# A change to a kernel

A Trainium2 kernel in raw Bass. Each change is traced through the code before it is run; then its result is given, and at the end why.

## The inputs

From the reference program:

~~~python
D_MODEL = 1024
BATCH = 1
SEQ = 512
DEPTH = 1
EPS = 1e-6
D_MIX = D_MODEL
RET_HEADS = 4
RET_DK = 128
RET_DV = 128
RET_WIDTH = RET_HEADS * RET_DV
RET_CHUNK = 128
RET_ROPE_THETA = 10000.0
DIFF_HEADS = 4
DIFF_DH = 64
DIFF_DV = 2 * DIFF_DH
DIFF_WIDTH = DIFF_HEADS * DIFF_DV
Q_BLOCK = 128
ROPE_THETA = 500000.0
ROT_DIM = DIFF_DH // 4
RET_Q = RET_HEADS * RET_DK
RET_K = RET_HEADS * RET_DK
RET_V = RET_HEADS * RET_DV
RET_G = RET_WIDTH
DIFF_Q = DIFF_HEADS * 2 * DIFF_DH
DIFF_K = DIFF_HEADS * 2 * DIFF_DH
DIFF_V = DIFF_HEADS * DIFF_DV
SPLITS = [RET_Q, RET_K, RET_V, RET_G, DIFF_Q, DIFF_K, DIFF_V]
D_IN_PROJ = sum(SPLITS)
N_EXPERTS = 32
TOP_K = 4
D_FF = D_MODEL
SWIGLU_LIMIT = 7.0
SWIGLU_ALPHA = 1.702
MOE_BLOCK = 128
kernel_name = "hybrid_retention_diffattn_moe_encoder"
~~~

The reference program's inputs, by name, type and shape:

~~~text
x: float32 [1, 512, 1024]
positions: int32 [1, 512]
norm1_w: float32 [1, 1024]
w_in: float32 [1, 1024, 3584]
ret_log_decay_fwd: float32 [1, 4]
ret_log_decay_bwd: float32 [1, 4]
ret_norm_w: float32 [1, 512]
q_norm_w: float32 [1, 64]
k_norm_w: float32 [1, 64]
lambda_q1: float32 [1, 64]
lambda_k1: float32 [1, 64]
lambda_q2: float32 [1, 64]
lambda_k2: float32 [1, 64]
diff_norm_w: float32 [1, 128]
w_out: float32 [1, 1024, 1024]
norm2_w: float32 [1, 1024]
w_router: float32 [1, 1024, 32]
b_router: float32 [1, 32]
w1: float32 [1, 32, 1024, 2048]
b1: float32 [1, 32, 2048]
w2: float32 [1, 32, 1024, 1024]
b2: float32 [1, 32, 1024]
~~~

## The kernel

This version passes the check below. Parts that the changes do not touch are left out, as marked.

~~~python
from contextlib import ExitStack
import concourse.bass as bass
from concourse import mybir
import numpy as np
P = 128
D = 1024
T = 512
NB = T // P
KD = D // P
HEADS = 4
DV = 128
DH = 64
ROT = DH // 4
NF8 = ROT // 2
NE = 32
TOPK = 4
W = 512
EPS = 1e-6
LIMIT = 7.0
ALPHA = 1.702
LAMBDA_INIT = 0.2
RING = 12
# ... lines 23 to 28 stand in the diff
ORDER = [0, 3, 5, 4, 1, 2]
FRONT_LOADS = [3, 3, 3, 0, 0, 0]
DIST = 896
PK = {}
_at = 0
for _n, _w in (("n1w", KD), ("n2w", KD), ("retw", HEADS), ("diffw", 1), ("invcol", 1), ("inv8", NF8), ("ldf", HEADS),
# ... lines 35 to 38 left out
GROUPS = [("Qd", 2048), ("Kd", 2560), ("Vd", 3072), ("Vr", 1024), ("G", 1536), ("Qr", 0), ("Kr", 512)]
TWO_PI = 2 * np.pi
C1 = 6.28125
C2 = float(np.float32(np.round((TWO_PI - C1) * 2**17) / 2**17))
# ... lines 43 to 49 stand in the diff
    ctx = ExitStack()
    with ctx:
        def sb(name, shape, dt=f32):
            return ctx.enter_context(nc.sbuf_tensor(name, shape, dt))
        def sem(name):
            return ctx.enter_context(nc.semaphore(name))
        ring = sb("ring", [P, RING, SLOT])
        X = sb("X", [P, NB, D])
# ... lines 58 to 61 left out
        ident = sb("ident", [P, P])
        before = sb("before", [P, P])
# ... lines 64 to 69 left out
        def tiny(*shape):
            n = int(np.prod(shape))
            a = small[:, small_used[0]:small_used[0] + n]
            small_used[0] += n
            if len(shape) == 2:
                a = a.rearrange("p (a b) -> p a b", a=shape[0])
            if len(shape) == 3:
                a = a.rearrange("p (a b c) -> p a b c", a=shape[0], b=shape[1])
            return a
        ssx, msx, rsx = tiny(2 * NB), tiny(2 * NB), tiny(2 * NB)
        ssq, msq, rsq = tiny(2, 32), tiny(2, 32), tiny(2, 32)
        negmax, rowsum, rowinv, lamc = tiny(32), tiny(32), tiny(32), tiny(16)
        sso, mso, rso = tiny(2, 16), tiny(2, 16), tiny(2, 16)
# ... lines 83 to 96 stand in the diff
            if len(split) == 2:
                return a.rearrange("p (a b) -> p a b", a=split[0])
            if len(split) == 3:
                return a.rearrange("p (a b c) -> p a b c", a=split[0], b=split[1])
            return a
# ... lines 102 to 126 left out
        qdT = slots(7, 1, HEADS)
        kdT = slots(8, 1, HEADS)
        vd = slots(9, 1, NB)
        mixT = slots(8, 2, KD)
        vr = slots(10, 1, NB)
# ... lines 132 to 150 stand in the diff
        ring_in = [sem(f"ring_in{s}") for s in range(RING)]
        consts, consts0 = sem("consts"), sem("consts0")
        dve, act_own = sem("dve_chain"), sem("act_chain")
        sq_x, ms_x, sd_x, rs_x, xs_ready, xT_done, hT_ready = (sem(n) for n in (
            "sq_x", "ms_x", "sd_x", "rs_x", "xs_ready", "xT_done", "hT_ready"))
        red_ready, trig_ready, dexp_in, dexp_ready, lam_in, lam_exp = (sem(n) for n in (
            "red_ready", "trig_ready", "dexp_in", "dexp_ready", "lam_in", "lam_exp"))
        proj_done, proj_evac, sq_used, ms_q, sd_q, qk_ready = (sem(n) for n in (
            "proj_done", "proj_evac", "sq_used", "ms_q", "sd_q", "qk_ready"))
        qkT_done, qkT_evac, rot_done, rope_done = (sem(n) for n in ("qkT_done", "qkT_evac", "rot_done", "rope_done"))
        sc_done, max_ready, exp_done, comb_done, aT_done, aT_evac, av_done, o_evac, o_sq = (sem(n) for n in (
            "sc_done", "max_ready", "exp_done", "comb_done", "aT_done", "aT_evac", "av_done", "o_evac", "o_sq"))
        ms_o, sd_o, o_ready, mixT_done, mixT_ready = (sem(n) for n in ("ms_o", "sd_o", "o_ready", "mixT_done", "mixT_ready"))
        sig_g, st_done, std_ready, yv_done, y_evac, y_sq = (sem(n) for n in (
            "sig_g", "st_done", "std_ready", "yv_done", "y_evac", "y_sq"))
        op_done, res_ready, h2_ready, h2T_done, h2T_ready, lg_done, lg_ready = (sem(n) for n in (
            "op_done", "res_ready", "h2_ready", "h2T_done", "h2T_ready", "lg_done", "lg_ready"))
# ... lines 168 to 181 stand in the diff
        def bank(b, a=0, n=W):
            return ps[:, b, a:a + n]
        def wide(b):
            return ps[:, b:b + 2, :]
        def spread(ap, n):
            return ap.unsqueeze(len(ap.shape)).to_broadcast(list(ap.shape) + [n])
# ... lines 188 to 194 left out
        def pair(s):
            return ring[:, s:s + 2, :].rearrange("p s (k n) -> p (s k) n", n=W)
        def over_count(eng):
            return eng.value_load(over_at[0:1, MAX_OVER:MAX_OVER + 1], min_val=0, max_val=MAX_OVER)
        def further(eng, one_pass):
            eng.wait_ge(over_ready, 1)
            n_over = over_count(eng)
            with eng.If(n_over > 0):
                with eng.Fori(0, n_over) as j:
                    at = eng.value_load(over_at[0:1, bass.ds(j, 1)], min_val=0, max_val=MAX_CHUNK * NE - 1)
                    e = eng.value_load(over_e[0:1, bass.ds(j, 1)], min_val=0, max_val=NE - 1)
                    one_pass(j + NE, e, at)
        block = ctx.enter_context(nc.Block())
        @block.sync
        def _(sp):
            for b in range(NB):
                sp.dma_start(X[:, b, :], x_v[b]).then_inc(x_in[b], 16)
            for g, (_, c) in enumerate(GROUPS):
                if g >= 3:
                    sp.wait_ge(proj_done, 4 * (g - 2))
                sp.dma_start(pair(2 * (g % 3)), w_in_v[:, :, c:c + W]).then_inc(ring_in[2 * (g % 3)], 16)
            for n in range(2):
                sp.wait_ge(proj_done, 4 * (5 + n))
                sp.dma_start(pair(2 + 2 * n), w_out_v[:, :, n * W:(n + 1) * W]).then_inc(ring_in[2 + 2 * n], 16)
            def load(e, c):
# ... lines 220 to 223 left out
                sp.dma_start(pair(2 * ORDER[c]), src.rearrange("a p k n -> p (a k) n")).then_inc(ring_in[2 * ORDER[c]], 16)
            for c in range(CHUNKS):
                s = ORDER[c]
                if c == 0:
                    sp.wait_ge(proj_done, 4 * 7)
                if s == 3:
                    sp.wait_ge(mixT_done, NB)
                    sp.wait_ge(sc_done, 2 * NB * HEADS)
                if s == 4:
                    sp.wait_ge(op_done, 2 * NB)
                if s == 5:
                    sp.wait_ge(yv_done, NB * HEADS)
                    sp.wait_ge(o_ready, 2)
                if s == 1:
                    sp.wait_ge(op_done, 2 * NB)
                load(0, c)
            def weights(n, e):
                for c in range(CHUNKS):
                    if c in (0, 2):
                        sp.wait_ge(chunk_used, 2 * n + (c // 2 - 1))
                    elif c < 4:
                        sp.wait_ge(up_done, 4 * n + (c - 3))
                    else:
                        sp.wait_ge(down_done, 2 * n + (c - 5))
                    load(e, c)
# ... lines 249 to 257 stand in the diff
        def _(pool):
            nc.gpsimd.memset(ident[:, :], 0.0).then_inc(consts0, 1)
            nc.gpsimd.memset(before[:, :], 1.0).then_inc(consts0, 1)
            nc.gpsimd.memset(swap[:, :], 0.0).then_inc(consts0, 1)
            nc.gpsimd.memset(ones[:, :], 1.0).then_inc(consts0, 1)
            pool.wait_ge(consts0, 4)
            nc.gpsimd.affine_select(out=ident[:, :], in_=ident[:, :], compare_op=ALU.not_equal, fill=1.0, base=0,
                                    pattern=[[-1, P]], channel_multiplier=1).then_inc(consts, 1)
            nc.gpsimd.affine_select(out=before[:, :], in_=before[:, :], compare_op=ALU.is_gt, fill=0.0, base=0,
                                    pattern=[[1, P]], channel_multiplier=-1).then_inc(consts, 1)
            nc.gpsimd.affine_select(out=swap[:, :], in_=swap[:, :], compare_op=ALU.not_equal, fill=-1.0, base=-DH,
                                    pattern=[[-1, P]], channel_multiplier=1).then_inc(consts0, 1)
            pool.wait_ge(consts0, 5)
            nc.gpsimd.affine_select(out=swap[:, :], in_=swap[:, :], compare_op=ALU.not_equal, fill=1.0, base=DH,
                                    pattern=[[-1, P]], channel_multiplier=1).then_inc(consts, 1)
            nc.gpsimd.iota(iota_s[:, :], pattern=[[1, P]], base=0, channel_multiplier=0,
# ... lines 274 to 281 stand in the diff
                pool.sem_inc(fetches, 1)
# ... lines 283 to 295 stand in the diff
            def link(ins):
                own[0] += 1
                ins.then_inc(act_own, 1)
                act.wait_ge(act_own, own[0])
            act.dma_start(par_sb[:, :], par).then_inc(par_in, 16)
            act.dma_start(pos_sb, pos).then_inc(pos_in, 16)
            act.dma_start(wr_sb[:, :, :], w_router.rearrange("a (k p) e -> p (a k) e", p=P)).then_inc(wr_in, 16)
            for b in range(NB):
                act.wait_ge(x_in[b], 16)
                nc.scalar.activation(sqs, X[:, b, :], ACT.Square, accum_out=ssx[:, b:b + 1]).then_inc(sq_x, 1)
# ... lines 306 to 311 left out
                nc.scalar.activation(xs[:, b % 2, :], X[:, b, :], ACT.Copy, scale=rsx[:, b:b + 1]).then_inc(xs_ready, 1)
# ... lines 313 to 315 left out
            nc.scalar.activation(cs_row[:, :, :], red[:, :, T:NANG], ACT.Sin).then_inc(trig_ready, 1)
# ... lines 317 to 320 left out
            def evac(j):
# ... lines 322 to 325 left out
                if name in ("Qd", "Kd"):
# ... lines 327 to 329 left out
                    nc.scalar.activation(sqs[:, (j % 2) * W:(j % 2 + 1) * W], src, ACT.Square).then_inc(proj_evac, 1)
                elif name in ("Qr", "Kr"):
# ... lines 332 to 334 left out
                    nc.scalar.activation(qsb[:, j % 2, :], src, ACT.Copy,
                                         scale=1.0 if name == "Qr" else P ** -0.5).then_inc(proj_evac, 1)
                else:
                    dst = {"Vd": vd, "Vr": vr, "G": gg}[name]
# ... lines 339 to 347 left out
            for g, dst in enumerate((qdT, kdT)):
                for i in range(NB):
                    act.wait_ge(qkT_done, 4 * g + i + 1)
                    nc.scalar.activation(dst[:, :, i * P:(i + 1) * P],
                                         bank(3 + i).rearrange("p (h t) -> p h t", h=HEADS), ACT.Copy,
                                         scale=DH ** -0.5 if g == 0 else 1.0).then_inc(qkT_evac, 1)
            def a_out(u):
# ... lines 355 to 357 left out
                nc.scalar.activation(aT[:, u % 2, :], bank(7), ACT.Copy).then_inc(aT_evac, 1)
            def o_out(i):
                act.wait_ge(av_done, HEADS * (i + 1))
# ... lines 361 to 363 left out
                nc.scalar.activation(sqs[:, 0:W], bank(2), ACT.Square).then_inc(o_evac, 1)
# ... lines 365 to 383 left out
            for i in range(NB):
                act.wait_ge(yv_done, NB * HEADS)
                if i == 0:
                    act.wait_ge(comb_done, NB * HEADS)
                nc.scalar.activation(yrow[:, i, :], bank(2 + i), ACT.Copy)
                if i >= 2:
                    act.wait_ge(y_sq, i - 1)
                nc.scalar.activation(sqs[:, (i % 2) * W:(i % 2 + 1) * W], bank(2 + i), ACT.Square).then_inc(y_evac, 1)
# ... lines 392 to 398 stand in the diff
                act.wait_ge(sq_x, NB + b + 1)
                act.wait_ge(ms_x, NB + b + 1)
                nc.scalar.activation(msx[:, NB + b:NB + b + 1], msx[:, NB + b:NB + b + 1], ACT.Sqrt).then_inc(sd_x, 1)
                act.wait_ge(rs_x, NB + b + 1)
                nc.scalar.activation(h2[:, b, :], X[:, b, :], ACT.Copy, scale=rsx[:, NB + b:NB + b + 1]).then_inc(h2_ready, 1)
            for b in range(NB):
                act.wait_ge(h2_ready, b + 1)
                act.dma_start(h2_v[b], h2[:, b, :]).then_inc(h2_stored, 16)
            act.wait_ge(ev_in, 1)
            nc.scalar.activation(ev, ev, ACT.Exp).then_inc(ev_ready, 1)
# ... lines 409 to 441 stand in the diff
            own = [0]
            def link(ins):
                own[0] += 1
                ins.then_inc(dve, 1)
                v.wait_ge(dve, own[0])
            TS, TT, STT = nc.vector.tensor_scalar, nc.vector.tensor_tensor, nc.vector.scalar_tensor_tensor
            def norm_x(b, k):
                v.wait_ge(sq_x, k + 1)
                TS(msx[:, k:k + 1], ssx[:, k:k + 1], 1.0 / D, EPS, ALU.mult, ALU.add).then_inc(ms_x, 1)
                v.wait_ge(sd_x, k + 1)
                nc.vector.reciprocal(rsx[:, k:k + 1], msx[:, k:k + 1]).then_inc(rs_x, 1)
            def norm_T(b):
# ... lines 454 to 456 left out
                TT(hT[:, :, b * P:(b + 1) * P], wide(2 * b).rearrange("p s (k t) -> p (s k) t", t=P),
                   spread(pcols("n1w"), P), ALU.mult).then_inc(hT_ready, 1)
# ... lines 459 to 464 left out
            v.wait_ge(consts, 5)
# ... lines 466 to 470 left out
            for s, shift in enumerate((0.0, 0.25)):
# ... lines 472 to 479 left out
                ins = TS(r, r, PI_LOW, -PI_LOW, ALU.min, ALU.max)
                if s:
                    ins.then_inc(red_ready, 1)
                else:
                    link(ins)
            for h in range(HEADS):
                link(TS(dtmp, dist, 0.0, pcols("ldb")[:, h:h + 1], ALU.min, ALU.mult))
                link(TS(decay[:, h, :], dist, 0.0, pcols("ldf")[:, h:h + 1], ALU.max, ALU.mult))
                ins = TT(decay[:, h, :], decay[:, h, :], dtmp, ALU.subtract)
# ... lines 489 to 509 left out
            def qk_rest(g):
# ... lines 511 to 513 left out
                for i in range(NB):
                    cell = r[:, i, :].rearrange("p (a c) -> p a c", a=8)
# ... lines 516 to 545 left out
            def rope(r):
                q = r % 2
                dst = (qrT if r < 4 else krT)[:, r % 4, :]
# ... lines 549 to 598 left out
            for k, half in enumerate((1, 0)):
                for i in range(NB):
                    t = 4 * k + i
                    v.wait_ge(mixT_done, t + 1)
                    src = bank(6 + t % 2).rearrange("p (h t) -> p h t", h=HEADS)
                    dst = mixT[:, 4 * half:4 * half + 4, i * P:(i + 1) * P]
                    if half:
                        TS(dst, src, dw, None, ALU.mult).then_inc(mixT_ready, 1)
                    else:
                        TT(dst, src, spread(pcols("retw"), P), ALU.mult).then_inc(mixT_ready, 1)
            def h2_T(b):
# ... lines 610 to 612 left out
                TT(h2T[:, b % 2, :].rearrange("p (k t) -> p k t", k=KD),
                   wide(4 + 2 * (b % 2)).rearrange("p s (k t) -> p (s k) t", t=P),
                   spread(pcols("n2w"), P), ALU.mult).then_inc(h2T_ready, 1)
            def choose(b):
                v.wait_ge(lg_done, b + 1)
                TT(logits[:, b, :], bank(b, 0, NE), pcols("brt"), ALU.add).then_inc(lg_ready, 1)
# ... lines 619 to 621 left out
            for b in range(NB):
                for s in range(2):
                    w = 2 * b + s
                    v.wait_ge(op_done, w + 1)
                    cell = X[:, b, s * W:(s + 1) * W]
                    TT(cell, bank(w % 4), cell, ALU.add).then_inc(res_ready, 1)
# ... lines 628 to 634 left out
            nc.vector.tensor_copy(topf, idx8[:, :, :]).then_inc(ev_in, 1)
            v.wait_ge(ev_in, 1)
            iota_e = iota_s[:, 0:NE].unsqueeze(1).to_broadcast([P, NB, NE])
            for k in range(TOPK):
                at = topf[:, :, k:k + 1].to_broadcast([P, NB, NE])
                if k == 0:
# ... lines 641 to 666 stand in the diff
                ins = TS(posm[:, c, :, :], eq.rearrange("p b e -> p e b"), -1.0 - CAP * c, None, ALU.add)
                if c == MAX_CHUNK - 1:
                    ins.then_inc(pos_ready, 1)
# ... lines 670 to 687 stand in the diff
                if t >= 2 or not first:
                    v.wait_ge(act_ready, 4 * n + (t - 1))
                TT(ub[:, t % 2, :].rearrange("p (m t) -> p m t", t=CAP), ps[:, t, 0:4 * CAP].rearrange("p (m t) -> p m t", t=CAP),
                   spread(b1_sb[:, bass.ds(e, 1), 4 * t:4 * t + 4].rearrange("p a m -> p (a m)"), CAP), ALU.add
                   ).then_inc(ub_ready, 1)
                glu, lin = ub[:, t % 2, 0:2 * CAP], ub[:, t % 2, 2 * CAP:4 * CAP]
                v.wait_ge(ub_ready, 4 * n + (t + 1))
                TS(glu, glu, LIMIT, None, ALU.min).then_inc(glu_ready, 1)
                TS(lin, lin, LIMIT, -LIMIT, ALU.min, ALU.max).then_inc(lin_ready, 1)
                v.wait_ge(lin_ready, 4 * n + (t + 1))
                STT(lin, lin, 1.0, glu, ALU.add, ALU.mult).then_inc(gl_ready, 1)
                v.wait_ge(gl_ready, 4 * n + (t + 1))
# ... lines 700 to 751 stand in the diff
                link(TS(key, iota_s[:, 0:NE], 1.0 + NE * c, None, ALU.add))
                link(STT(key, bank(1, NB * NE, NE), float(CAP * c), key, ALU.is_gt, ALU.mult))
            keys = over_key.rearrange("p c e -> p (c e)")
# ... lines 755 to 759 left out
            link(TS(over_some, over_top, 0.0, None, ALU.is_gt))
            link(nc.vector.reduce_sum(over_n, over_some, AX.X))
            link(nc.vector.tensor_copy(over_at[:, MAX_OVER:MAX_OVER + 1], over_n))
# ... lines 763 to 789 stand in the diff
            pe.wait_ge(consts, 5)
            for b in range(NB):
                pe.wait_ge(xs_ready, b + 1)
                for k in range(KD):
                    t = TR(bank(2 * b + k // 4, (k % 4) * P, P), xs[:, b % 2, k * P:(k + 1) * P], ident[:, :])
# ... lines 795 to 813 left out
            def rotate(r):
                pe.wait_ge(proj_evac, 20 + r + 1)
                MM(bank(r % 2), swap[:, :], qsb[:, r % 2, :], start=True, stop=True).then_inc(rot_done, 1)
# ... lines 817 to 943 left out
            for b in range(NB):
                for c in range(b + 1):
                    m = MM(bank(1, b * NE, NE), (before if c == b else ones)[:, :], mask[:, c, :],
                           start=c == 0, stop=c == b)
# ... lines 948 to 968 stand in the diff
            def up(n, q, r):
                t, j = divmod(r, 4)
                c = 2 * (t // 2) + j // 2
                if r % 8 == 0:
                    weights(n, c)
                    if r == 0:
                        pe.wait_ge(htE_ready, n + 1)
                if r % 8 == 2:
                    weights(n, c)
                col = (2 * (t % 2) + j % 2) * P
                for k in range(KD):
                    m = MM(bank(t, j * CAP, CAP), pair(2 * ORDER[c])[:, k, col:col + P],
                           htE[:, q, k * CAP:(k + 1) * CAP], start=k == 0, stop=k == KD - 1)
                if j == 3:
# ... lines 983 to 1061 stand in the diff
           w_out, norm2_w, w_router, b_router, w1, b1, w2, b2):
    import concourse.bacc as bacc
    from concourse.bass_utils import run_bass_kernel_spmd as run
    def rows(a):
        return np.broadcast_to(np.asarray(a).reshape(1, -1), (P, np.asarray(a).size))
# ... lines 1067 to 1069 left out
    par = np.concatenate([
        np.asarray(norm1_w).reshape(KD, P).T, np.asarray(norm2_w).reshape(KD, P).T,
        np.asarray(ret_norm_w).reshape(HEADS, P).T, np.asarray(diff_norm_w).reshape(1, P).T,
        np.concatenate([inv_ret, inv_ret]).reshape(P, 1), rows(inv_diff),
        rows(ret_log_decay_fwd), rows(ret_log_decay_bwd), rows(q_norm_w), rows(k_norm_w),
# ... lines 1075 to 1082 stand in the diff
    aps = {n: nc.dram_tensor(f"in_{n}", a.shape, mybir.dt.from_np(a.dtype), kind="ExternalInput").ap()
# ... lines 1084 to 1089 stand in the diff
~~~

## The check

Each version is built for the chip and then run in the instruction-level simulator with its race detector on. The run must end, and the outputs must be finite and agree with the reference within bounds. A version can fail by a data race, a semaphore race, a deadlock, NaN or inf, wrong values, a read of memory that it has not written, or a refusal by the build. The simulator fills memory that was never written with NaN and refuses most reads of bytes that still belong to an earlier tile.

## Change 1, to the kernel above

~~~diff
--- before.py
+++ after.py
@@ -23,6 +23,7 @@
 SLOT = 2048
 CAP = 96
 MAX_CHUNK = -(-T // CAP)
+ASSIGNED = T * TOPK
 MAX_OVER = 24
 CHUNKS = 6
 W1_COLS = [0, D, W, D + W]
@@ -43,7 +44,7 @@
 C3 = float(np.float32(TWO_PI - C1 - C2))
 MAGIC = 1.5 * 2.0**23
 PI_LOW = 3.1415925
-def build_layer(nc, x, w_in, w_out, w_router, w1, b1t, w2, b2t, par, pos, h2_rows, out):
+def build_layer(nc, x, w_in, w_out, w_router, w1, b1t, w2, b2, par, pos, h2_rows, y_rows, out):
     f32, i32, u32 = mybir.dt.float32, mybir.dt.int32, mybir.dt.uint32
     f32r = mybir.dt.float32r
     ALU, ACT, AX = mybir.AluOpType, mybir.ActivationFunctionType, mybir.AxisListType
@@ -83,14 +84,14 @@
         lamt, lam2, neglam, dw = tiny(2), tiny(2), tiny(1), tiny(1)
         top8, topf, ev, gate4, esum = tiny(NB, 8), tiny(NB, 8), tiny(NB, TOPK), tiny(NB, TOPK), tiny(NB)
         idx8 = sb("idx8", [P, NB, 8], u32)
-        gate_y = tiny(1)
-        gate_s = tiny(2)
+        token_row = tiny(NB)
+        place_id, vacant = tiny(1), tiny(1)
         over_top = tiny(MAX_OVER)
         over_n = tiny(1)
         over_some = tiny(MAX_OVER)
         over_at = sb("over_at", [P, MAX_OVER + 1], i32)
         over_e = sb("over_e", [P, MAX_OVER], i32)
-        place_idx = sb("place_idx", [P, 2], u32)
+        place_idx, place_row = sb("place_idx", [P, 2], u32), sb("place_row", [P, 2], u32)
         arena = sb("arena", [P, 15872])
         def cut(at, n, *split):
             a = arena[:, at:at + n]
@@ -132,19 +133,20 @@
         gg = slots(11, 1, NB)
         posm = cut(0, MAX_CHUNK * NE * NB, MAX_CHUNK, NE, NB)
         b1_sb = cut(768, NE * 16, NE, 16)
-        b2_sb = cut(1280, NE * KD, NE, KD)
-        idgate = cut(1536, NE * NB * 2, NE, NB, 2)
+        gatesT = arena[0:NE, 1280:1280 + T]
         logits, mask = cut(1792, NB * NE, NB, NE), cut(1920, NB * NE, NB, NE)
         eq, gts = cut(2048, NB * NE, NB, NE), cut(2176, NB * NE, NB, NE)
-        over_key = cut(2048, (MAX_CHUNK - 1) * NE, MAX_CHUNK - 1, NE)
+        over_key = cut(2304, (MAX_CHUNK - 1) * NE, MAX_CHUNK - 1, NE)
         ub, sg = cut(2304, 8 * CAP, 2, 4 * CAP), cut(3072, 4 * CAP, 2, 2 * CAP)
         actT = cut(3456, KD * CAP, KD, CAP)
-        ybT = cut(6144, KD * CAP, KD, CAP)
-        htE = cut(6912, 2 * KD * CAP, 2, KD * CAP)
-        onehot = cut(8448, NB * CAP, NB, CAP)
+        b2_sb = arena[0:NE, 6144:6144 + D]
+        htE = cut(7168, 2 * KD * CAP, 2, KD * CAP)
+        onehot = cut(8704, NB * CAP, NB, CAP)
+        tokens = cut(10112, NE * NB * 2, NE, NB, 2)
+        choice = cut(2304, NB * NE, NB, NE)
+        yrows = arena[0:CAP, 9088:9088 + D]
         hrow = HT[0:CAP, 0:2 * D].rearrange("p (q d) -> p q d", q=2)
-        cmat = sb("cmat", [CAP, 2, T], f32r)
-        yhi, ylo = sb("yhi", [CAP, D], f32r), sb("ylo", [CAP, D], f32r)
+        chosen = ring.rearrange("p s c -> p (s c)")[:, 0:NB * TOPK * D].rearrange("p (b k d) -> p b k d", b=NB, k=TOPK)
         ps = ctx.enter_context(nc.psum_tensor("ps", [P, 8, W], f32))
         x_in = [sem(f"x_in{b}") for b in range(NB)]
         par_in, pos_in, wr_in, b1_in, b2_in = sem("par_in"), sem("pos_in"), sem("wr_in"), sem("b1_in"), sem("b2_in")
@@ -168,14 +170,18 @@
         ev_in, ev_ready, mask_ready, rank_done, pos_ready, h2_stored = (sem(n) for n in (
             "ev_in", "ev_ready", "mask_ready", "rank_done", "pos_ready", "h2_stored"))
         over_ready = sem("over_ready")
-        b_in, gate_ready, fetches = sem("b_in"), sem("gate_ready"), sem("fetches")
+        b_in, fetches, tokens_ready = sem("b_in"), sem("fetches"), sem("tokens_ready")
+        y_stored = [sem(f"y_stored{q}") for q in range(2)]
+        gts_ready, gT_done, gT_ready, bias_done, bias_added = (sem(n) for n in (
+            "gts_ready", "gT_done", "gT_ready", "bias_done", "bias_added"))
+        all_stored, vacant_ready = sem("all_stored"), sem("vacant_ready")
+        chosen_in = [sem(f"chosen_in{b}") for b in range(NB)]
         row_in = [sem(f"row_in{q}") for q in range(2)]
         (hot_ready, idx_done, idx_ready, hrT_done, htE_ready, up_done, ub_ready, glu_ready, lin_ready, gl_ready,
-         sg_ready, act_ready, chunk_used, down_done, yb_ready, yT_done, yhi_ready, y_ready, ct_done, c_ready, cmb_done,
-         cmb_added, out_done) = (sem(n) for n in (
+         sg_ready, act_ready, chunk_used, down_done, y_ready, sum_ready, out_done) = (sem(n) for n in (
              "hot_ready", "idx_done", "idx_ready", "hrT_done", "htE_ready", "up_done", "ub_ready", "glu_ready",
-             "lin_ready", "gl_ready", "sg_ready", "act_ready", "chunk_used", "down_done", "yb_ready", "yT_done",
-             "yhi_ready", "y_ready", "ct_done", "c_ready", "cmb_done", "cmb_added", "out_done"))
+             "lin_ready", "gl_ready", "sg_ready", "act_ready", "chunk_used", "down_done", "y_ready", "sum_ready",
+             "out_done"))
         def pcols(name):
             a, b = PK[name]
             return par_sb[:, a:b]
@@ -249,9 +255,12 @@
             with sp.Fori(1, NE) as n:
                 weights(n, n)
             further(sp, lambda n, e, at: weights(n, e))
-            n_over = over_count(sp)
-            for b in range(NB):
-                sp.wait_ge(cmb_added, 8 * n_over + (8 * (NE - 1) + 2 * (b + 1)))
+            sp.wait_ge(all_stored, 1)
+            for b in range(NB):
+                sp.dma_start(chosen[:, b, :, :], y_rows[b * P * TOPK:(b + 1) * P * TOPK, :].rearrange(
+                    "(p k) d -> p k d", k=TOPK)).then_inc(chosen_in[b], 16)
+            for b in range(NB):
+                sp.wait_ge(sum_ready, TOPK * (b + 1))
                 sp.dma_start(out_v[b], X[:, b, :]).then_inc(out_done, 16)
             sp.wait_ge(out_done, 16 * NB)
         @block.gpsimd
@@ -274,8 +283,12 @@
                            allow_small_or_imprecise_dtypes=True).then_inc(consts, 1)
             nc.gpsimd.iota(dist, pattern=[[1, DIST]], base=-(T - P), channel_multiplier=-1,
                            allow_small_or_imprecise_dtypes=True).then_inc(consts, 1)
-            pool.wait_ge(yv_done, NB * HEADS)
-            nc.gpsimd.iota(idgate[:, :, :, 0], pattern=[[0, NE], [P, NB]], base=0, channel_multiplier=1,
+            nc.gpsimd.iota(place_id, pattern=[[0, 1]], base=0, channel_multiplier=1,
+                           allow_small_or_imprecise_dtypes=True).then_inc(consts, 1)
+            nc.gpsimd.iota(token_row, pattern=[[TOPK * P, NB]], base=-ASSIGNED, channel_multiplier=TOPK,
+                           allow_small_or_imprecise_dtypes=True).then_inc(consts, 1)
+            pool.wait_ge(mixT_done, 2 * NB)
+            nc.gpsimd.iota(tokens[:, :, :, 0], pattern=[[0, NE], [P, NB]], base=0, channel_multiplier=1,
                            allow_small_or_imprecise_dtypes=True).then_inc(consts, 1)
             def fetch(n, q):
                 pool.wait_ge(idx_ready, n + 1)
@@ -283,13 +296,29 @@
                 nc.gpsimd.indirect_dma_start(hrow[:, q, :], None, h2_rows,
                                              bass.IndirectOffsetOnAxis(ap=place_idx[0:CAP, q:q + 1], axis=0)
                                              ).then_inc(row_in[q], 16)
+            def put(n, q):
+                pool.wait_ge(y_ready, n + 1)
+                pool.sem_inc(fetches, 1)
+                nc.gpsimd.indirect_dma_start(y_rows, bass.IndirectOffsetOnAxis(ap=place_row[0:CAP, q:q + 1], axis=0),
+                                             yrows, None).then_inc(y_stored[q], 16)
             pool.wait_ge(h2_stored, 16 * NB)
             fetch(0, 0)
+            fetch(1, 1)
             with pool.Fori(0, NE // 2 - 1) as i:
-                fetch(2 * i + 1, 1)
+                put(2 * i, 0)
                 fetch(2 * i + 2, 0)
-            fetch(NE - 1, 1)
-            further(pool, lambda n, e, at: fetch(n, 0))
+                put(2 * i + 1, 1)
+                fetch(2 * i + 3, 1)
+            put(NE - 2, 0)
+            put(NE - 1, 1)
+            def over_pass(n, e, at):
+                fetch(n, 0)
+                put(n, 0)
+            further(pool, over_pass)
+            n_over = over_count(pool)
+            pool.wait_ge(y_stored[0], 16 * n_over + 8 * NE)
+            pool.wait_ge(y_stored[1], 8 * NE)
+            pool.sem_inc(all_stored, 1)
         @block.scalar
         def _(act):
             own = [0]
@@ -392,7 +421,7 @@
             act.wait_ge(ms_o, 2)
             nc.scalar.activation(mso[:, 1, :], mso[:, 1, :], ACT.Sqrt).then_inc(sd_o, 1)
             act.dma_start(b1_sb, b1t.rearrange("p (e n) -> p e n", e=NE)).then_inc(b_in, 16)
-            act.dma_start(b2_sb, b2t.rearrange("p (e n) -> p e n", e=NE)).then_inc(b_in, 16)
+            act.dma_start(b2_sb, b2.rearrange("a e d -> (a e) d")).then_inc(b_in, 16)
             for b in range(NB):
                 act.wait_ge(res_ready, 2 * (b + 1))
                 nc.scalar.activation(sqs, X[:, b, :], ACT.Square, accum_out=ssx[:, NB + b:NB + b + 1]).then_inc(sq_x, 1)
@@ -409,33 +438,29 @@
             def gate_sigmoid(n, t):
                 act.wait_ge(glu_ready, 4 * n + (t + 1))
                 nc.scalar.activation(sg[:, t % 2, :], ub[:, t % 2, 0:2 * CAP], ACT.Sigmoid, scale=ALPHA).then_inc(sg_ready, 1)
-            def y_high(n):
-                act.wait_ge(yT_done, n + 1)
-                nc.scalar.activation(yhi[:, :], ps[0:CAP, 6:8, :], ACT.Copy, scale=gate_y[0:CAP, 0:1]
-                                     ).then_inc(yhi_ready, 1)
-            def c_out(n, q):
-                act.wait_ge(ct_done, n + 1)
-                nc.scalar.activation(cmat[:, q, :], ps[0:CAP, 7, :], ACT.Copy).then_inc(c_ready, 1)
-            def expert(n, q, first=False, last=False):
-                gate_sigmoid(n, 0)
-                if not first:
-                    y_high(n - 1)
-                for t in range(1, 4):
-                    gate_sigmoid(n, t)
-                if not last:
-                    c_out(n + 1, 1 - q)
-            c_out(0, 0)
-            expert(0, 0, first=True)
-            with act.Fori(0, NE // 2 - 1) as i:
-                expert(2 * i + 1, 1)
-                expert(2 * i + 2, 0)
-            expert(NE - 1, 1, last=True)
-            y_high(NE - 1)
-            def over_pass(n, e, at):
-                c_out(n, 0)
+            def y_out(n, q, before):
+                act.wait_ge(down_done, 2 * n + 2)
+                if before is not None:
+                    act.wait_ge(y_stored[1 - q], before)
+                nc.scalar.activation(yrows, ps[0:CAP, 4:6, :], ACT.Copy).then_inc(y_ready, 1)
+            def gate_sigmoids(n):
                 for t in range(4):
                     gate_sigmoid(n, t)
-                y_high(n)
+            def over_pass(n, e, at):
+                gate_sigmoids(n)
+                act.wait_ge(y_stored[1], 8 * NE)
+                y_out(n, 1, 16 * n - 8 * NE)
+            act.wait_ge(gT_done, 1)
+            nc.scalar.activation(gatesT, ps[0:NE, 2, :], ACT.Copy).then_inc(gT_ready, 1)
+            gate_sigmoids(0)
+            y_out(0, 0, None)
+            with act.Fori(0, NE // 2 - 1) as i:
+                gate_sigmoids(2 * i + 1)
+                y_out(2 * i + 1, 1, 16 * i + 16)
+                gate_sigmoids(2 * i + 2)
+                y_out(2 * i + 2, 0, 16 * i + 16)
+            gate_sigmoids(NE - 1)
+            y_out(NE - 1, 1, 8 * NE)
             further(act, over_pass)
         @block.vector
         def _(v):
@@ -641,26 +666,19 @@
                     link(TT(mask, iota_e, at, ALU.is_equal))
                 else:
                     link(TT(eq, iota_e, at, ALU.is_equal))
+                    if k == 1:
+                        link(nc.vector.tensor_copy(choice, eq))
+                    else:
+                        link(STT(choice, eq, float(k), choice, ALU.mult, ALU.add))
                     ins = TT(mask, mask, eq, ALU.add)
                     if k == TOPK - 1:
                         ins.then_inc(mask_ready, 1)
                     else:
                         link(ins)
-            v.wait_ge(ev_ready, 1)
-            link(nc.vector.reduce_sum(esum, ev, AX.X))
-            link(nc.vector.reciprocal(esum, esum))
-            link(TT(gate4, ev, spread(esum, TOPK), ALU.mult))
-            for k in range(TOPK):
-                at = topf[:, :, k:k + 1].to_broadcast([P, NB, NE])
-                link(TT(eq, iota_e, at, ALU.is_equal))
-                if k == 0:
-                    link(TT(gts, eq, gate4[:, :, k:k + 1].to_broadcast([P, NB, NE]), ALU.mult))
-                else:
-                    link(TT(eq, eq, gate4[:, :, k:k + 1].to_broadcast([P, NB, NE]), ALU.mult))
-                    link(TT(gts, gts, eq, ALU.add))
-            link(nc.vector.tensor_copy(idgate[:, :, :, 1], gts.rearrange("p b e -> p e b")))
+            v.wait_ge(consts, 8)
+            link(TT(tokens[:, :, :, 1], choice.rearrange("p b e -> p e b"), token_row.unsqueeze(1).to_broadcast([P, NE, NB]),
+                    ALU.add))
             v.wait_ge(rank_done, 1)
-            v.wait_ge(consts, 6)
             link(TS(eq, bank(1, 0, NB * NE).rearrange("p (b e) -> p b e", b=NB), 1.0, None, ALU.add))
             link(TT(eq, eq, mask, ALU.mult))
             for c in range(MAX_CHUNK):
@@ -670,18 +688,40 @@
                 else:
                     link(ins)
             v.wait_ge(pos_ready, 1)
+            v.wait_ge(ev_ready, 1)
+            link(nc.vector.reduce_sum(esum, ev, AX.X))
+            link(nc.vector.reciprocal(esum, esum))
+            link(TT(gate4, ev, spread(esum, TOPK), ALU.mult))
+            def chose(k, out):
+                link(TT(out, iota_e, topf[:, :, k:k + 1].to_broadcast([P, NB, NE]), ALU.is_equal))
+            def all_gates():
+                for k in range(TOPK):
+                    dst = eq if k else gts
+                    chose(k, dst)
+                    link(TT(dst, dst, gate4[:, :, k:k + 1].to_broadcast([P, NB, NE]), ALU.mult))
+                    if k:
+                        ins = TT(gts, gts, eq, ALU.add)
+                        if k == TOPK - 1:
+                            ins.then_inc(gts_ready, 1)
+                        else:
+                            link(ins)
             def hot(n, at):
                 TT(onehot, iota_s[:, 0:CAP].unsqueeze(1).to_broadcast([P, NB, CAP]),
                    spread(posm.rearrange("p c e b -> p (c e) b")[:, bass.ds(at, 1), :].rearrange("p a b -> p (a b)"), CAP), ALU.is_equal
                    ).then_inc(hot_ready, 1)
-            def places(n, q):
+            def places(n, q, stored=None):
                 v.wait_ge(idx_done, n + 1)
-                nc.vector.tensor_copy(place_idx[0:CAP, q:q + 1], ps[0:CAP, 5, 480:481])
-                nc.vector.tensor_copy(gate_s[0:CAP, q:q + 1], ps[0:CAP, 5, 481:482]).then_inc(idx_ready, 1)
+                if stored is not None:
+                    v.wait_ge(y_stored[q], stored)
+                nc.vector.tensor_copy(place_idx[0:CAP, q:q + 1], ps[0:CAP, 6, 0:1])
+                at = ps[0:CAP, 6, 1:2]
+                STT(vacant[0:CAP], at, 0.0, place_id[0:CAP], ALU.is_ge, ALU.mult).then_inc(vacant_ready, 1)
+                v.wait_ge(vacant_ready, n + 1)
+                STT(place_row[0:CAP, q:q + 1], at, float(ASSIGNED), vacant[0:CAP], ALU.add, ALU.add).then_inc(idx_ready, 1)
             def columns(n, q):
                 v.wait_ge(hrT_done, n + 1)
                 TT(htE[:, q, :].rearrange("p (k t) -> p k t", k=KD),
-                   ps[:, 4:6, 0:4 * CAP].rearrange("p s (k t) -> p s k t", t=CAP),
+                   ps[:, 6:8, CAP:5 * CAP].rearrange("p s (k t) -> p s k t", t=CAP),
                    spread(pcols("n2w").rearrange("p (s k) -> p s k", s=2), CAP), ALU.mult).then_inc(htE_ready, 1)
             def swiglu(n, e, t, first=False):
                 v.wait_ge(up_done, 4 * n + (t + 1))
@@ -700,52 +740,20 @@
                 v.wait_ge(sg_ready, 4 * n + (t + 1))
                 TT(actT[:, 2 * t:2 * t + 2, :], lin.rearrange("p (m t) -> p m t", t=CAP),
                    sg[:, t % 2, :].rearrange("p (m t) -> p m t", t=CAP), ALU.mult).then_inc(act_ready, 1)
-            def y_bias(n, e):
-                for s in range(2):
-                    v.wait_ge(down_done, 2 * n + (s + 1))
-                    TT(ybT[:, 4 * s:4 * s + 4, :], ps[:, 4 + s, 0:4 * CAP].rearrange("p (m t) -> p m t", t=CAP),
-                       spread(b2_sb[:, bass.ds(e, 1), 4 * s:4 * s + 4].rearrange("p a m -> p (a m)"), CAP), ALU.add
-                       ).then_inc(yb_ready, 1)
-            def y_gate(n, q):
-                nc.vector.tensor_copy(gate_y[0:CAP, 0:1], gate_s[0:CAP, q:q + 1]).then_inc(gate_ready, 1)
-            def y_low(n):
-                v.wait_ge(yhi_ready, n + 1)
-                STT(ylo[:, :].rearrange("p (s c) -> p s c", s=2), ps[0:CAP, 6:8, :], gate_y[0:CAP, 0:1],
-                    yhi[:, :].bitcast(f32).rearrange("p (s c) -> p s c", s=2), ALU.mult, ALU.subtract
-                    ).then_inc(y_ready, 1)
-            def add_sum(n, i):
-                v.wait_ge(cmb_done, 8 * n + (i + 1))
-                b, s = divmod(i, 2)
-                cell = X[:, b, s * W:(s + 1) * W]
-                TT(cell, bank(6 + i % 2), cell, ALU.add).then_inc(cmb_added, 1)
-            def expert(n, q, first=False, last=False):
+            def expert(n, q, stored=None, first=False, last=False):
                 if not last:
-                    v.wait_ge(ct_done, n + 1)
+                    v.wait_ge(idx_done, n + 1)
                     hot(n + 1, n + 1)
                 swiglu(n, n, 0, first)
                 if not last:
-                    places(n + 1, 1 - q)
-                if not first:
-                    y_low(n - 1)
-                swiglu(n, n, 1, first)
-                if not first:
-                    for i in range(3):
-                        add_sum(n - 1, i)
-                swiglu(n, n, 2, first)
-                if not first:
-                    for i in range(3, 6):
-                        add_sum(n - 1, i)
+                    places(n + 1, 1 - q, stored)
+                for t in range(1, 4):
+                    swiglu(n, n, t, first)
                 if not last:
                     columns(n + 1, 1 - q)
-                if not first:
-                    add_sum(n - 1, 6)
-                swiglu(n, n, 3, first)
-                if not first:
-                    add_sum(n - 1, 7)
-                y_gate(n, q)
-                y_bias(n, n)
             v.wait_ge(b_in, 32)
             hot(0, 0)
+            all_gates()
             places(0, 0)
             for c in range(1, MAX_CHUNK):
                 key = over_key[:, c - 1, :]
@@ -763,27 +771,29 @@
             link(TS(over_at[:, 0:MAX_OVER], over_top, -1.0, None, ALU.add))
             TS(over_e[:, :], over_at[:, 0:MAX_OVER], NE - 1, None, ALU.bitwise_and).then_inc(over_ready, 1)
             columns(0, 0)
+            for w in range(2 * NB):
+                v.wait_ge(bias_done, w + 1)
+                cell = X[:, w // 2, w % 2 * W:(w % 2 + 1) * W]
+                TT(cell, bank((6, 7, 2, 3)[w % 4]), cell, ALU.add).then_inc(bias_added, 1)
             expert(0, 0, first=True)
             with v.Fori(0, NE // 2 - 1) as i:
-                expert(2 * i + 1, 1)
-                expert(2 * i + 2, 0)
+                expert(2 * i + 1, 1, 16 * i + 16)
+                expert(2 * i + 2, 0, 16 * i + 16)
             expert(NE - 1, 1, last=True)
-            y_low(NE - 1)
-            for i in range(2 * NB):
-                add_sum(NE - 1, i)
             def over_pass(n, e, at):
-                v.wait_ge(ct_done, n)
+                v.wait_ge(idx_done, n)
                 hot(n, at)
-                places(n, 0)
+                places(n, 0, 16 * n - 8 * NE)
                 columns(n, 0)
                 for t in range(4):
                     swiglu(n, e, t)
-                y_gate(n, 0)
-                y_bias(n, e)
-                y_low(n)
-                for i in range(2 * NB):
-                    add_sum(n, i)
             further(v, over_pass)
+            for b in range(NB):
+                v.wait_ge(chosen_in[b], 16 * TOPK)
+                for k in range(TOPK):
+                    STT(X[:, b, :], chosen[:, b, k, :], gate4[:, b, k:k + 1], X[:, b, :], ALU.mult, ALU.add
+                        ).then_inc(sum_ready, 1)
+                    v.wait_ge(sum_ready, TOPK * b + k + 1)
         @block.tensor
         def _(pe):
             MM, TR = nc.tensor.matmul, nc.tensor.transpose
@@ -948,21 +958,17 @@
             for c in range(NB):
                 m = MM(bank(1, NB * NE, NE), ones[:, :], mask[:, c, :], start=c == 0, stop=c == NB - 1)
             m.then_inc(rank_done, 1)
-            def index(n, e, q):
+            def index(n, e):
                 pe.wait_ge(hot_ready, n + 1)
                 for b in range(NB):
-                    m = MM(ps[0:CAP, 5, 480:482], onehot[:, b, :],
-                           idgate[:, bass.ds(e, 1), b, :].rearrange("p a c -> p (a c)"), start=b == 0, stop=b == NB - 1)
+                    m = MM(ps[0:CAP, 6, 0:2], onehot[:, b, :],
+                           tokens[:, bass.ds(e, 1), b, :].rearrange("p a c -> p (a c)"), start=b == 0, stop=b == NB - 1)
                 m.then_inc(idx_done, 1)
             def turn_rows(n, q, k_th):
                 pe.wait_ge(row_in[q], k_th)
                 for k in range(KD):
-                    m = TR(bank(4 + k // 4, (k % 4) * CAP, CAP), hrow[:, q, k * P:(k + 1) * P], ident[0:CAP, 0:CAP])
+                    m = TR(bank(6 + k // 4, (k % 4 + 1) * CAP, CAP), hrow[:, q, k * P:(k + 1) * P], ident[0:CAP, 0:CAP])
                 m.then_inc(hrT_done, 1)
-            def turn_hot(n):
-                for b in range(NB):
-                    m = TR(ps[0:CAP, 7, b * P:(b + 1) * P], onehot[:, b, :], ident[:, :])
-                m.then_inc(ct_done, 1)
             def weights(n, c):
                 s = ORDER[c]
                 pe.wait_ge(ring_in[2 * s], 16 * n + 16 * (FRONT_LOADS[s] + 1))
@@ -983,79 +989,56 @@
                     m.then_inc(up_done, 1)
                 elif r % 8 == 5:
                     m.then_inc(chunk_used, 1)
-            def spread_sum(n, q, i):
-                b, s = divmod(i, 2)
-                if i == 0:
-                    pe.wait_ge(y_ready, n + 1)
-                    pe.wait_ge(c_ready, n + 1)
-                if i >= 2:
-                    pe.wait_ge(cmb_added, 8 * n + (i - 1))
-                for part in (yhi, ylo):
-                    m = MM(bank(6 + i % 2), cmat[:, q, b * P:(b + 1) * P], part[:, s * W:(s + 1) * W],
-                           start=part is yhi, stop=part is ylo)
-                m.then_inc(cmb_done, 1)
             def down(n):
                 for s in range(2):
                     weights(n, 4 + s)
-                    for j in range(4):
-                        for k in range(KD):
-                            if s == 0 and j == 0 and k % 2 == 0:
-                                pe.wait_ge(act_ready, 4 * n + (k // 2 + 1))
-                            m = MM(bank(4 + s, j * CAP, CAP), pair(2 * ORDER[4 + s])[:, k, j * P:(j + 1) * P],
-                                   actT[:, k, :], start=k == 0, stop=k == KD - 1)
+                    for k in range(KD):
+                        if s == 0 and k % 2 == 0:
+                            pe.wait_ge(act_ready, 4 * n + (k // 2 + 1))
+                        m = MM(ps[0:CAP, 4 + s, :], actT[:, k, :], pair(2 * ORDER[4 + s])[:, k, :],
+                               start=k == 0, stop=k == KD - 1)
                     m.then_inc(down_done, 1)
-            def turn_y(n):
-                pe.wait_ge(yb_ready, 2 * n + 2)
-                for k in range(KD):
-                    m = TR(ps[0:CAP, 6 + k // 4, (k % 4) * P:(k % 4 + 1) * P], ybT[:, k, :], ident[:, :])
-                m.then_inc(yT_done, 1)
             def expert(n, q, rows_next, first=False, last=False):
                 for r in range(4):
                     up(n, q, r)
                 if not last:
-                    index(n + 1, n + 1, 1 - q)
+                    index(n + 1, n + 1)
+                for r in range(4, 16):
+                    up(n, q, r)
+                if not last:
+                    turn_rows(n + 1, 1 - q, rows_next)
                 if not first:
-                    pe.wait_ge(c_ready, n + 1)
-                    turn_y(n - 1)
-                for r in range(4, 8):
-                    up(n, q, r)
-                for r in range(8, 16):
-                    up(n, q, r)
-                    if not first:
-                        spread_sum(n - 1, 1 - q, r - 8)
-                    if r == 13 and not last:
-                        turn_rows(n + 1, 1 - q, rows_next)
-                if not last:
-                    if not first:
-                        pe.wait_ge(cmb_added, 8 * n)
-                    turn_hot(n + 1)
-                    pe.wait_ge(htE_ready, n + 2)
+                    pe.wait_ge(y_ready, n)
                 down(n)
-            index(0, 0, 0)
+            def gate_biases():
+                for w in range(2 * NB):
+                    if w >= 4:
+                        pe.wait_ge(bias_added, w - 3)
+                    MM(bank((6, 7, 2, 3)[w % 4]), gatesT[:, w // 2 * P:(w // 2 + 1) * P], b2_sb[:, w % 2 * W:(w % 2 + 1) * W],
+                       start=True, stop=True).then_inc(bias_done, 1)
+            index(0, 0)
+            pe.wait_ge(gts_ready, 1)
+            for b in range(NB):
+                m = TR(ps[0:NE, 2, b * P:(b + 1) * P], gts[:, b, :], ident[:, :])
+            m.then_inc(gT_done, 1)
             turn_rows(0, 0, 16)
-            turn_hot(0)
-            pe.wait_ge(c_ready, 1)
+            pe.wait_ge(gT_ready, 1)
+            pe.wait_ge(b_in, 32)
+            pe.wait_ge(htE_ready, 1)
+            gate_biases()
+            pe.wait_ge(bias_added, 2 * NB)
             expert(0, 0, 16, first=True)
             with pe.Fori(0, NE // 2 - 1) as i:
                 expert(2 * i + 1, 1, 16 * i + 32)
                 expert(2 * i + 2, 0, 16 * i + 32)
             expert(NE - 1, 1, None, last=True)
-            pe.wait_ge(cmb_added, 8 * (NE - 1))
-            turn_y(NE - 1)
-            for i in range(2 * NB):
-                spread_sum(NE - 1, 1, i)
             def over_pass(n, e, at):
-                index(n, e, 0)
+                index(n, e)
                 turn_rows(n, 0, 16 * n + (16 - 16 * (NE // 2)))
-                pe.wait_ge(cmb_added, 8 * n)
-                turn_hot(n)
                 for r in range(16):
                     up(n, 0, r)
+                pe.wait_ge(y_ready, n)
                 down(n)
-                pe.wait_ge(c_ready, n + 1)
-                turn_y(n)
-                for i in range(2 * NB):
-                    spread_sum(n, 0, i)
             further(pe, over_pass)
 def kernel(x, positions, norm1_w, w_in, ret_log_decay_fwd, ret_log_decay_bwd, ret_norm_w,
            q_norm_w, k_norm_w, lambda_q1, lambda_k1, lambda_q2, lambda_k2, diff_norm_w,
@@ -1075,8 +1058,7 @@
         rows(lambda_q1), rows(lambda_k1), rows(lambda_q2), rows(lambda_k2), rows(b_router)], axis=1)
     pos = np.concatenate([rows(positions), np.asarray(positions).reshape(NB, P).T], axis=1)
     b1t = np.asarray(b1).reshape(NE, 2, 4, 2, P).transpose(4, 0, 2, 1, 3).reshape(P, NE * 16)
-    b2t = np.asarray(b2).reshape(NE, KD, P).transpose(2, 0, 1).reshape(P, NE * KD)
-    arrays = {"x": x, "w_in": w_in, "w_out": w_out, "w_router": w_router, "w1": w1, "w2": w2, "b1t": b1t, "b2t": b2t,
+    arrays = {"x": x, "w_in": w_in, "w_out": w_out, "w_router": w_router, "w1": w1, "w2": w2, "b1t": b1t, "b2": b2,
               "par": par, "pos": pos}
     arrays = {n: np.ascontiguousarray(a) for n, a in arrays.items()}
     nc = bacc.Bacc("TRN2", target_bir_lowering=False, num_devices=1, dynamic_dma_scratch_size=4096)
@@ -1084,6 +1066,7 @@
            for n, a in arrays.items()}
     out = nc.dram_tensor("out", (1, T, D), mybir.dt.float32, kind="ExternalOutput").ap()
     h2_rows = nc.dram_tensor("h2_rows", (T, D), mybir.dt.float32, kind="Internal").ap()
-    build_layer(nc, out=out, h2_rows=h2_rows, **aps)
+    y_rows = nc.dram_tensor("y_rows", (ASSIGNED + CAP, D), mybir.dt.float32, kind="Internal").ap()
+    build_layer(nc, out=out, h2_rows=h2_rows, y_rows=y_rows, **aps)
     r = run(nc, [{f"in_{n}": a for n, a in arrays.items()}], core_ids=[0])
     return r.results[0]["out"]
~~~

### Trace

1. The hunks in diff order.
- Constants: `ASSIGNED` = 512*4 = 2048.
- Signature: `b2` replaces `b2t`, and `y_rows` is new.
- Small tiles: `token_row`, `place_id`, `vacant`, `place_row` replace the gate tiles.
- Arena: `gatesT`, `b2_sb`, `htE`, `onehot`, `tokens`, `choice`, `yrows`, `over_key` are placed or moved. `chosen` views the ring. `cmat`, `yhi`, `ylo` go.
- Semaphores: `y_stored[2]`, `gts_ready`, `gT_done`, `gT_ready`, `bias_done`, `bias_added`, `all_stored`, `vacant_ready`, `chosen_in[4]`, `sum_ready`, `tokens_ready` come; the combine semaphores go.
- SP: loads `chosen` from `y_rows`, then stores X.
- Pool: three iotas, scattered `put`, final `all_stored`.
- ACT: `b2` load, `gatesT` copy, `y_out`.
- DVE: choice, tokens, gates, row indices, bias add, final weighted sum.
- PE: index in bank 6, row transposes in banks 6 and 7, down product in banks 4 and 5, bias products in banks 6, 7, 2, 3.
- Host: `b2` input and `y_rows` of 2048+96 rows.

2. Do the arena cuts collide? `posm` 0..768, `b1_sb` 768..1280, `gatesT` 1280..1792, `logits` and `mask` to 2048, `eq` to 2176, `gts` to 2304, `ub` 2304..3072, `sg` to 3456, `actT` to 4224. `b2_sb` is 6144..7168, `htE` 7168..8704, `onehot` 8704..9088, `yrows` 9088..10112, `tokens` 10112..10368. Only `choice` and `over_key` share `ub`. `choice` is last read by the linked `tokens` add, `over_key` comes later on DVE, and `ub` is first written in `expert(0, 0, first=True)` after the `over_ready` chain. These live-time overlaps close. The earlier owners of 6144..7168 and of 9088 upward are in lines left out, so whether the early `b2_sb` load or the `tokens` iota meets an older tile cannot be decided here.

3. Are the row numbers right? `choice` starts as `eq` for k=1, so the k=0 expert holds 0; then k=2 and 3 add `float(k)`. `token_row` gives 4*(128b+p)-2048. Token 511 with k=3 gives -1 and token 0 with k=0 gives -2048. An empty place sums to 0. `STT(vacant..., is_ge, mult)` yields the place number only for that, and `place_row` adds 2048. Used rows land in 0..2047 and empty ones in 2048..2143, inside `ASSIGNED + CAP`. Duplicates inside one scatter, which the Trainium skill's DMA page warns of, do not arise: empty places get distinct rows.

4. Who writes `token_row` before it is read? Five old increments of `consts` plus `place_id`, `token_row` and `tokens` make 8; `v.wait_ge(consts, 8)` stands before the add. The older waits for 5 are met by increments of one engine, in its issue sequence; the eight values add up.

5. Do `put` and `y_out` counts match? For n=0 there is no prior wait. For n=1, `y_out(1, 1, 16)` waits on `y_stored[0]` >= 16, the put of 0. For n=2 it waits on `y_stored[1]` >= 16, the put of 1. A middle trip i=7: n=15 waits on `y_stored[0]` >= 128, puts 0,2,..,14, which are eight. The last, n=31, waits on 256, sixteen even puts. First overflow n=32: `16 * n - 8 * NE` = 256 on `y_stored[0]`, with `y_stored[1]` at 256. So `yrows` is rewritten only after its scatter has landed, and successive scatters to the same empty rows are ordered. No two puts share a semaphore while in flight.

6. Can the index tiles be overwritten during a put? `expert(1, 1, 16)` calls `places(2, 0, 16)`, waiting on `y_stored[0]`. `expert(2, 0, 16)` calls `places(3, 1, 16)`, waiting on put(1). Pool order is fetch 0, fetch 1, put 0, fetch 2, put 1, fetch 3. Put 1 needs `y_ready` 2, from down(1), which PE finishes before expert 2. Fetch 2 needs `idx_ready` 3, from expert 1. No circle in the loop. In overflow, `places(n, 0, 16n-256)` matches the even stream.

7. Row waits: `turn_rows(1, 1, 16)`, then `turn_rows(2, 0, 32)` and `turn_rows(3, 1, 32)` at i=0; n=32 waits 16*32-240 = 272, after sixteen even fetches plus one. They agree.

8. PSUM: could PE and another engine meet in one bank? In bank 6, index(n+1) follows `htE_ready` n+1, so `columns(n)` has read it. `turn_rows(n+1)` follows `row_in`, hence `idx_ready`, hence the reads at columns 0:2. In banks 4 and 5, `down(n)` waits `y_ready` n, the end of `y_out(n-1)`. Bias products in 6, 7, 2, 3 wait `gT_ready` and `htE_ready`, and reuse after four waits `bias_added` w-3; `pe.wait_ge(bias_added, 2 * NB)` precedes expert 0. That wait also follows the DVE reads of bank 1 for overflow. `start=b == 0` in bank 6 clears bits only, and the transposes beside it do not accumulate. Closed.

9. New operands: `gatesT` and `b2_sb` both start at partition 0 over 32 partitions, and each bias product fills 512 columns, one bank. `pe.wait_ge(b_in, 32)` covers the `b2` load. Each new STT in `places` takes at most one PSUM tensor, as the Trainium skill's PSUM page requires.

10. Is the ring free for `chosen`? It uses 16384 of 24576 elements. `sp.wait_ge(all_stored, 1)` follows all puts, so every weight product behind them is complete. `y_rows` rows 0..2047 are all written, one for each token and choice, provided overflow passes fit. Closed.

11. Final sum. SP issues, once per b, one DMA covering all four k: `sp.dma_start(chosen[:, b, :, :], ...).then_inc(chosen_in[b], 16)`. The `k=TOPK` is inside `rearrange`, not a Python loop. Each `chosen_in[b]` is a separate semaphore, so it ends at 16.

DVE waits `v.wait_ge(chosen_in[b], 16 * TOPK)`, which is 64. Is there another increment? The name appears only in its creation, that DMA and this wait; it is new in this diff, so no omitted line of the old code raises it. The Trainium skill's DMA page says a DMA's engine completions together add up to its increment, 16 here, whatever the number of rows. 64 is never reached.

12. Consequence: at b=0 DVE stops before the first STT, so `sum_ready` stays 0. SP has issued its four loads and then waits `sum_ready` >= 4 for `out_v[0]`. Nothing else can release either; no output is stored. This does not depend on timing or on n_over.

13. Ranking. The hang at `chosen_in[0]` (16 against 64) is certain on every schedule. An earlier fault could come only from the unseen arena owners in step 2; the printed expert loop, overflow passes and PSUM reuse balance. The forecast is a hang at the end of the kernel.

Verdict before the run: it deadlocks (chance of passing: 2 in 100).

### Result

The version deadlocked.

~~~text
DeadlockException: Deadlock detected!
simulate(): machine quiescent with 9 timeline(s) still parked — deadlock:
  The program has branches, so an instruction said to be still to come may never run.
  Core 0: DVE is stuck at I-2132 (TensorScalarPtr, kernel.py:794): chosen_in0 (Sem194) is 16 and must be >= 64. Everything found on this core that adds to it has run; SP I-227 (DMACopy, kernel.py:260) is the last in program order.
  Core 0: SP is stuck at I-232 (DMACopy, kernel.py:264): sum_ready (Sem215) is 0 and must be >= 4. DVE I-2132 (TensorScalarPtr, kernel.py:794) would add 1, but DVE is stuck at it; 15 more instructions would add to it.
  Core 0: PE is stuck at I-4159 (EventSemaphore): barrier_Pool_Activation_PE_DVE_SP_release (Sem97) is 0 and must be >= 1. PL I-4166 (EventSemaphore) would add 4, but comes 1 instruction after I-4165, where PL is stuck.
  Core 0: ACT is stuck at I-4157 (EventSemaphore): barrier_Pool_Activation_PE_DVE_SP_release (Sem97) is 0 and must be >= 1. PL I-4166 (EventSemaphore) would add 4, but comes 1 instruction after I-4165, where PL is stuck.
  Core 0: PL is stuck at I-4165 (EventSemaphore): barrier_Pool_Activation_PE_DVE_SP_gather (Sem96) is 2 and must be >= 4. DVE I-4160 (Drain, just after kernel.py:794) would add 1, but c
~~~

## Trying a fix

Steps 11 and 12 already found this fault: `chosen_in0` is 16 and must be >= 64 at DVE I-2132, and SP I-232 waits for `sum_ready`, 0 against 4. The DVE wait has to ask for 16, the whole increment of its one DMA.

~~~diff
--- before.py
+++ after.py
@@ -790,5 +790,5 @@
             further(v, over_pass)
             for b in range(NB):
-                v.wait_ge(chosen_in[b], 16 * TOPK)
+                v.wait_ge(chosen_in[b], 16)
                 for k in range(TOPK):
                     STT(X[:, b, :], chosen[:, b, k, :], gate4[:, b, k:k + 1], X[:, b, :], ALU.mult, ALU.add
~~~

Each `chosen_in[b]` is raised to 16 by one DMA that fills all four choices, so the wait for 16 covers every read of `chosen[:, b, k, :]`. `sum_ready` then reaches 4, 8, 12 and 16, which the SP waits match. The remaining risk is what the hang hid: a wrong sum, or a race. All five engines had otherwise reached their last instructions, which speaks for the counts elsewhere. Chance of passing: 88 in 100.

The patched version passed the check.

The run passed, so the simulator bears out the one-line change; the patched version was not run on a chip. It cures the fault, since 16 still covers the whole transfer, and gives up nothing. The forecast's "All five engines had otherwise reached their last instructions" is false: PE, ACT and Pool stood at the closing barrier, DVE before its first weighted sum, and SP before its first `out_v` store.

## Why change 1 failed

The rule is arithmetic in the code: a wait may ask for no more than the increments that can run without it add, here those of the issued DMA. The Trainium skill's DMA page adds that a DMA issued from SP with an increment of 16 brings its semaphore 16 in all, whatever the transfer's shape. Before the change the final sums waited on `cmb_done`, which PE raised once for each pair of matmuls (`yhi` and `ylo`) that fills one bank. A chip would hang too: no instruction supplies the other 48. A chip was not run.

The trace in hindsight. The trace's forecast was right, and step 11 decided it; step 12 followed it to SP.

Step 11 words the page's rule loosely: on an SP queue the issuing sequencer supplies the counts of engines that the DMA does not use, so engine completions alone need not make 16. The total is 16 either way.

Step 2 left the earlier owners of the `b2_sb` and `tokens` bytes open, on left-out lines. The stop did not settle that; the pass of the patched version does for the simulator, and it supports the counts of steps 5 to 8 there, those of the overflow passes only as far as the run took such passes, which the messages do not show.

Step 10's proviso that the overflow passes fit could have been closed as far as their number goes. An expert with c assignments, c at least 1, needs (c - 1) // `CAP` further passes, so 2048 assignments allow at most 21, below `MAX_OVER` = 24. Only part of how `over_top` picks them stands in printed lines.

To carry over. When a change adds a batched DMA with its own semaphore, count the `then_inc` calls actually issued per semaphore and compare their sum with the wait; a factor inside `rearrange` issues no extra transfer.
